# A change to a kernel

A Trainium2 kernel in raw Bass. Each change is traced through the code before it is run; then its result is given, and at the end why.

## The inputs

From the reference program:

~~~python
D_MODEL = 1024
BATCH = 1
SEQ = 256
DEPTH = 2
CTX_LEN = 256
GRID_W = 64
N_HEADS = 16
HEAD_DIM = D_MODEL // N_HEADS
D_FF = 2816
N_MIXERS = 2
NA_KH_MAX = 8
NA_KW = 16
NA_QC = 16
NA_KBW = 2 * NA_KW
CONV_W = 3
ROPE_BASE = 10000.0
N_MOD = 9
N_NA_LAYERS = (DEPTH + N_MIXERS - 1) // N_MIXERS
N_CONV_LAYERS = DEPTH // N_MIXERS
DN_ALPHA = (2.0 * DEPTH) ** 0.25
DN_BETA = (8.0 * DEPTH) ** -0.25
LN_EPS = 1e-6
N_META = 16
CHUNK = 128
PAD = CHUNK
ROPE_THETA = 10000.0
EPS = 1e-6
LB_FLOOR = 1e-30
RET_HEADS = 4
RET_DK = 128
RET_DV = 256
HG_HEADS = 8
HG_DK = 128
HG_DV = 128
DA_HEADS = 8
DA_DH = 64
DA_DV = 2 * DA_DH
N_BRANCH = 3
BRANCH_WIDTH = 1024
Q_BLOCK = 128
MASK_VALUE = -1e30
RET_QK_W = RET_HEADS * RET_DK
RET_V_W = RET_HEADS * RET_DV
HG_K_W = HG_HEADS * HG_DK
HG_V_W = HG_HEADS * HG_DV
DA_QK_W = DA_HEADS * 2 * DA_DH
DA_V_W = DA_HEADS * DA_DV
IN_WIDTH = sum(IN_SPLITS)
F32 = jnp.float32
_drawn_inputs = setup_inputs
def setup_inputs(seed=0):
    out = dict(first_inputs(seed))
    for name, value in second_inputs(seed + 1).items():
        if name != "x":
            out[name + "_2"] = value
    return out
def setup_inputs(seed=0):
    import zlib
    import numpy as np
    out = dict(_drawn_inputs(seed))
    spreads = {}
    factors = {'na_rpb': 26.951,
     'hg_lb_2': 13.119,
     'da_subln_g_2': 4.827,
     'norm_ffn_g_2': 2.842,
     'ffn_conv_b_2': 5.51,
     'norm_final_g_2': 8.114}
    for name, (base, spread) in spreads.items():
        noise = np.random.default_rng([zlib.crc32(name.encode()), seed]).standard_normal(out[name].shape)
        drawn = base * np.exp(spread * noise) if base else spread * noise
        out[name] = jnp.asarray(drawn.astype(out[name].dtype))
    for name, factor in factors.items():
        out[name] = (out[name] * factor).astype(out[name].dtype)
    return out
~~~

## The kernel

This version passes the check below. Parts that the changes do not touch are left out, as marked.

~~~python
from contextlib import ExitStack
import math
import numpy as np
import concourse.bass as bass
from concourse import mybir
F32 = mybir.dt.float32
F32R = mybir.dt.float32r
I32 = mybir.dt.int32
ALU = mybir.AluOpType
ACT = mybir.ActivationFunctionType
AX = mybir.AxisListType
P = 128
D = 1024
KT = D // P
F = 2816
FT = F // P
SEQ = 256
# ... lines 18 to 20 left out
T2 = N_META + SEQ
# ... lines 22 to 32 left out
GRID_W, GRID_H = 64, SEQ // 64
RH = 4
HH = 8
DH = 8
# ... lines 37 to 39 left out
TURN = 4
CHUNKS = ((0, 128), (128, 128), (256, 16))
# ... lines 42 to 94 left out
    for n, (t0, w) in enumerate(CHUNKS):
# ... lines 96 to 110 left out
def gemm_steps(w):
    steps = []
    def add(name, units, src, layer=0, t0=0, T=SEQ, kch=SHALLOW, unroll=False):
        steps.append(dict(name=name, units=units, src=src, layer=layer, t0=t0, T=T, kch=kch, unroll=unroll))
    def plain(ap, col0=0):
        v = ap.rearrange("(k p) n -> p k n", p=P)
        def src(u, k0, nk):
# ... lines 118 to 121 left out
    def paired(ap, first, second):
        v = ap.rearrange("(k p) n -> p k n", p=P)
        def src(u, k0, nk):
# ... lines 125 to 127 left out
    for layer in range(DEPTH):
        for r in range(3):
            T = T1 if (layer, r) == (0, 0) else SEQ
            if r != 1:
                half = 0 if r == 0 else 1
# ... lines 133 to 147 left out
    for layer in range(DEPTH):
# ... lines 149 to 173 left out
    U, S = 0, 0
# ... lines 175 to 186 left out
RPB_W = 128
def two_block_kernel(nc, w, tokens, meta, cols_d, const1_d, const2_d, rpb_d, rpb_skew, out_d):
    steps, n_chunks = gemm_steps(w)
    ctx = ExitStack()
    with ctx:
        def sem(name):
            return ctx.enter_context(nc.semaphore(name))
        base = 16512
        arena = nc.sbuf_usable_end - 64
        class Region:
            def __init__(self, at):
                self.at = at
            def take(self, name, shape, dt=F32):
                off = (self.at + 31) // 32 * 32
                size = 4 * int(np.prod(shape[1:]))
                self.at = off + size
                assert self.at <= arena, (name, self.at, arena)
                return nc.alloc_sbuf_tensor_at(name, shape, dt, offset=off)
        R = Region(base)
# ... lines 206 to 213 left out
        ones = R.take("ones", [P, P])
# ... lines 215 to 217 left out
        RS = R.take("RS", [P, 2, T1])
        epsc = R.take("epsc", [P, 2])
        dst = R.take("dst", [P, 4, 4])
        common_end = R.at
        A = Region(common_end)
# ... lines 223 to 250 left out
        NQ = A4.take("NQ", [P, KT, SEQ])
        NK = A4.take("NK", [P, KT, T1])
# ... lines 253 to 264 left out
        A5.at = max(A5.at, e1_end)
        con2 = Region(arena // 32 * 32 - 4 * NC2 - 32).take("con2", [P, NC2])
        B = Region(common_end)
        H = B.take("H", [P, KT, T2])
        NHh = B.take("NHh", [P, KT, T2], F32R)
        nhl_at = B.at
        NHl = B.take("NHl", [P, KT, T2], F32R)
        SQ = Region(nhl_at).take("SQ", [P, KT, T2])
        b_inner = B.at
        Y = B.take("Y", [P, KT, T2])
        oh_at = B.at
        OH = B.take("OH", [P, KT, T2], F32R)
# ... lines 277 to 285 stand in the diff
        assert B.at <= arena - 4 * NC2 - 96
        QB = Region(oh_at).take("QB", [P, KT, T2])
        QB1 = Region(x_at).take("QB1", [P, KT, T2])
        DEC = Region(x_at).take("DEC", [P, 3 * RH, T2])
# ... lines 290 to 296 stand in the diff
        G2L = B2.take("G2L", [P, FT, T2], F32R)
        CB = B2.take("CB", [P, 4, T2])
        SG2 = B2.take("SG2", [P, 4, T2])
        assert B2.at <= arena - 4 * NC2 - 96
        TN = Region(b_inner).take("TN", [P, KT, T2])
        PS = ctx.enter_context(nc.psum_tensor("PS", [P, 8, PW], F32))
# ... lines 303 to 314 left out
        s_free = sem("units_evacuated")
# ... lines 316 to 330 left out
        s_var = sem("square_sums")
# ... lines 332 to 401 left out
        def bc(ap, n):
            return bass.AP(ap.tensor, ap.offset, [ap.ap[0], [0, n], *ap.ap[1:]])
        def sm(name, c=0):
            names = ("ag", "ag_", "gate", "gate_", "xg", "xb", "ab", "ab_", "lbm0", "lbm1", "olb0", "olb1",
                     "sub", "lam", "t0", "t1", "t2", "t3")
            at = names.index(name + "_" * c) * KT
            return small[:, at:at + KT]
# ... lines 409 to 413 left out
        def bank(p, j, n=1):
# ... lines 415 to 421 left out
        def ones_sum(dst, src, n):
            for k in range(n):
                last = nc.tensor.matmul(dst, ones[:], src[:, k, :], start=(k == 0), stop=(k == n - 1))
            return last
# ... lines 426 to 458 left out
        s_rope2 = sem("roped")
# ... lines 460 to 462 left out
        s_rd = sem("ret_scores_decayed")
# ... lines 464 to 480 left out
        s_hf = sem("hg_forget_pairs")
        s_hr = sem("hg_right_exponents")
# ... lines 483 to 489 stand in the diff
        s_ot = sem("head_gated")
        s_oth = sem("head_high")
        s_tail_low = sem("head_low")
# ... lines 493 to 502 left out
        s_rxl = sem("rms_low_halves")
        s_meta = sem("meta_loaded")
# ... lines 505 to 562 stand in the diff
            if n:
                pe.wait_ge(s_vc, 3 * (3 * s["layer"] + s["values"]) + n)
            else:
                pe.wait_ge(s_free, s["U0"] + 2)
            for f in range(KT):
                last = nc.tensor.transpose(PS[0:wd, 4 + f // 4, (f % 4) * P:(f % 4 + 1) * P],
                                           src[:, f, t0:t0 + wd], ident)
            last.then_inc(s_vt, 1)
        def values_act(act, s, n):
            t0, wd = CHUNKS[n]
            act.wait_ge(s_vt, 3 * (3 * s["layer"] + s["values"]) + n + 1)
            nc.scalar.copy(VT[0:wd, n, :].rearrange("p (a t) -> p a t", a=2), PS[0:wd, 4:6, :]).then_inc(s_vc, 1)
        def rope_first(s):
            return 24 * s["layer"] + (8 if s["at"] == 7168 else 0)
        def rope_pe(pe, s, tiles, freed):
            first = rope_first(s)
            rot = cc("rot_d" if s["at"] == 7168 else "rot_r", P)
            pe.wait_ge(s_free, freed)
            for u in tiles:
                if first + u >= 2:
                    pe.wait_ge(s_rope1, first + u - 1)
                nc.tensor.matmul(PS[:, 6 + u % 2, 0:T2], rot, MI[:, u, :], start=True, stop=True).then_inc(s_rot, 1)
        def rope_dve(dve, s, tiles):
            first = rope_first(s)
            sin = cc("sin_d" if s["at"] == 7168 else "sin_r")
            for u in tiles:
# ... lines 589 to 600 stand in the diff
            for u in range(n):
                pool.wait_ge(s_rot, first + u + 1)
                nc.gpsimd.tensor_tensor(MI[:, u, :], MI[:, u, :], cos, ALU.mult).then_inc(s_ropec, 1)
        def ret_pe(pe, layer, U_end, early):
            pe.wait_ge(s_free, U_end + 2)
            u0, hh0 = 3 * RH * layer, tail_first(layer, 0)
            pe.wait_ge(s_rope2, 24 * layer + 8)
            pe.wait_ge(s_vc, 3 * (3 * layer + 1))
            for u in range(3 * RH):
                h, n = divmod(u, 3)
                t0, wd = CHUNKS[n]
                if u >= 4:
# ... lines 613 to 666 stand in the diff
                    dve.wait_ge(s_rs, u0 + 3 * h + n + 1)
                    nc.vector.scalar_tensor_tensor(ret_scores(h, n)[0:wd, t0:T2],
# ... lines 669 to 686 stand in the diff
            nc.tensor.matmul(PS[:, 6, 0:2], ones[:], sm("t0")[:, 0:2], start=True, stop=True).then_inc(s_lams, 1)
        def lambda_act(act, layer):
            act.wait_ge(s_lams, layer + 1)
            nc.scalar.activation(sm("t1")[:, 0:2], PS[:, 6, 0:2], ACT.Exp).then_inc(s_lame, 1)
        def lambda_products(layer):
            lp = COLS["lam"] + 4 * layer
            nc.vector.tensor_tensor(sm("t0")[:, 0:2], cols[:, lp:lp + 4:2], cols[:, lp + 1:lp + 4:2],
# ... lines 694 to 699 left out
            link(nc.vector.tensor_scalar(sm("sub")[:, 0:1], col("subln", layer), 1.0 - lambda_init, None, ALU.mult))
        def da_pe(pe, s, U_end, early):
            layer = s["layer"]
            pe.wait_ge(s_free, U_end + 2)
            u0, hh0 = DU * layer, tail_first(layer, 2)
            rope_pe(pe, s, (14, 15), U_end + 2)
            pe.wait_ge(s_vc, 3 * (3 * layer + 3))
            for t in range(DU + 7):
                if t < DU:
                    h, n = divmod(t, 3)
                    t0, wd = CHUNKS[n]
                    if t >= 2:
                        pe.wait_ge(s_dm, u0 + t - 1)
                    if n == 0:
                        pe.wait_ge(s_rope2, 24 * layer + 17 + h)
                    for m in range(2):
                        r = slice(64 * m, 64 * m + 64)
                        last = nc.tensor.matmul(PS[0:wd, 2 * (t % 2) + m, 0:t0 + wd], MI[r, h, t0:t0 + wd],
                                                MI[r, 8 + h, 0:t0 + wd], start=True, stop=True)
                    last.then_inc(s_ds, 1)
                if 6 <= t < DU + 6:
                    u = t - 6
                    h, n = divmod(u, 3)
# ... lines 723 to 732 stand in the diff
                        last.then_inc(s_o, 1)
                    if n != 2:
                        last.then_inc(s_dp, 1)
                if 4 <= t < DU + 4:
# ... lines 737 to 739 left out
                    pe.wait_ge(s_dw, u0 + u + 1)
                    if u:
                        pe.wait_ge(s_dc, u0 + u)
                    for c in range(n + 1):
                        k0, kw = CHUNKS[c]
                        last = nc.tensor.transpose(PS[0:kw, 4, c * P:c * P + wd], MG[0:wd, u % 2, k0:k0 + kw],
                                                   con1[0:wd, 0:wd])
# ... lines 747 to 759 stand in the diff
                    t0, wd = CHUNKS[n]
                    act.wait_ge(s_dt, u0 + u + 1)
                    if u >= 2:
                        hu, nu = divmod(u - 2, 3)
                        if nu == 2:
                            act.wait_ge(s_o, hh0 + hu + 1)
                        else:
                            act.wait_ge(s_dp, 2 * (DH * layer + hu) + nu + 1)
# ... lines 768 to 774 left out
                if 2 <= t < DU + 2:
                    u = t - 2
                    h, n = divmod(u, 3)
                    t0, wd = CHUNKS[n]
                    act.wait_ge(s_dx, u0 + u + 1)
                    for m in range(2):
                        e = MJ[0:wd, 2 * (u % 4) + m, 0:t0 + wd]
# ... lines 782 to 807 stand in the diff
                    t0, wd = CHUNKS[n]
                    dve.wait_ge(s_de, u0 + u + 1)
                    st = dst[0:wd, u % 4, :]
                    link(nc.vector.reciprocal(st[:, 2:4], st[:, 2:4]))
                    if u >= 2:
                        dve.wait_ge(s_dt, u0 + u - 1)
# ... lines 814 to 818 left out
                if 1 <= t <= DU:
# ... lines 820 to 822 left out
                    dve.wait_ge(s_ds, u0 + u + 1)
                    b = 2 * (u % 2)
                    c = 2 * (u % 4)
                    s = MJ[0:wd, c:c + 2, 0:t0 + wd]
                    if u >= 4:
                        dve.wait_ge(s_dw, u0 + u - 3)
                    mask = bc(con2[0:wd, C2["dmask"] + n * T2:C2["dmask"] + n * T2 + t0 + wd], 2)
                    nc.vector.scalar_tensor_tensor(s, PS[0:wd, b:b + 2, 0:t0 + wd], 64 ** -0.5, mask,
# ... lines 831 to 840 stand in the diff
                    early_split(1)
            early_gate(0)
# ... lines 843 to 848 stand in the diff
        ST = flat(CBT)[:, 0:2 * D].rearrange("p (n f) -> p n f", n=2)
        LEVEL_PE = 1 + 2 * NL
# ... lines 851 to 893 left out
        def hg_pe(pe, layer, U_end, early):
            pe.wait_ge(s_free, U_end + 2)
# ... lines 896 to 900 left out
            hg_scores(K_, Q_).then_inc(s_ht, 1)
# ... lines 902 to 915 left out
            for n in range(2):
                pe.wait_ge(s_ha, a + HA_KT + n + 1)
                for h in range(HH):
                    f = slice(h * P, (h + 1) * P)
                    last = nc.tensor.matmul(PS[:, 4 * (1 - n) + h // 4, (h % 4) * P:(h % 4 + 1) * P],
                                            KDT[:, n, f], VT[:, n, f], start=True, stop=True)
                last.then_inc(s_ht, 1)
# ... lines 923 to 951 stand in the diff
        HA_LEVEL = 1
        HA_KT = HA_LEVEL + NL + 2
        HAC = HA_KT + 2
        HPO = 2 + NL
        def hg_logs(act, layer):
            act.wait_ge(s_hf, 4 * (layer + 1))
            nc.scalar.activation(EX[:], EX[:], ACT.Ln)
            nc.scalar.activation(CBT, CBT, ACT.Ln).then_inc(s_ha, 1)
        def level_exps(act, layer, n):
# ... lines 961 to 964 left out
            nc.scalar.activation(e, e, ACT.Exp).then_inc(s_ha, 1)
        def hg_act(act, layer, early_split, early_gate):
# ... lines 967 to 972 left out
            nc.scalar.activation(sm("t0"), CBT[:, :, 2 * P - 1], ACT.Exp).then_inc(s_ha, 1)
            act.wait_ge(s_hd, d + HD_END + 1)
            nc.scalar.activation(EX[:, :, 0:2 * P], EX[:, :, 0:2 * P], ACT.Exp).then_inc(s_ha, 1)
            for n in range(2):
                act.wait_ge(s_ht, t + LEVEL_PE + n + 1)
                nc.scalar.copy(KDT[:, n, :].rearrange("p (a t) -> p a t", a=2),
                               PS[:, 2 * n:2 * n + 2, :]).then_inc(s_ha, 1)
# ... lines 980 to 1010 stand in the diff
            left_exponents(pool, layer, 0)
        def left_exponents(pool, layer, n):
# ... lines 1013 to 1020 left out
            nc.gpsimd.tensor_tensor(left, ref, cl, ALU.subtract).then_inc(s_hp, 1)
        def hg_pool(pool, layer):
# ... lines 1023 to 1027 left out
            nc.gpsimd.tensor_tensor(Q_, Q_, MJ[:], ALU.mult).then_inc(s_hp, 1)
# ... lines 1029 to 1080 left out
        def hg_dve(dve, link, layer, early_split, early_gate):
# ... lines 1082 to 1096 left out
            def pick_level(n, c):
# ... lines 1098 to 1104 left out
                for t0, wd, src in parts:
                    src = src.rearrange("p a (h t) -> p (a h) t", t=wd)
# ... lines 1107 to 1110 left out
            def end_exponents():
# ... lines 1112 to 1115 left out
                nc.vector.tensor_tensor(e2, ref, c2, ALU.subtract).then_inc(s_hd, 1)
# ... lines 1117 to 1132 left out
            nc.vector.tensor_tensor(k2, k2, EX[:, :, 0:2 * P], ALU.mult).then_inc(s_hd, 1)
# ... lines 1134 to 1136 left out
            nc.vector.tensor_copy(ST[:, 0, :].rearrange("p (a t) -> p a t", a=2), PS[:, 4:6, :]).then_inc(s_hd, 1)
            dve.wait_ge(s_hd, d + HD_END + 3)
            dve.wait_ge(s_ht, t + LEVEL_PE + 4)
            for h in range(HH):
                f = slice(h * P, (h + 1) * P)
                last = nc.vector.scalar_tensor_tensor(ST[:, 1, f], ST[:, 0, f], sm("t0")[:, h:h + 1],
                                                      PS[:, h // 4, (h % 4) * P:(h % 4 + 1) * P],
                                                      ALU.mult, ALU.add)
            last.then_inc(s_hd, 1)
            early_gate(1)
# ... lines 1147 to 1168 stand in the diff
            pe.wait_ge(s_mod, ADA // TURN)
            for n in range(4):
                if n >= 2:
# ... lines 1172 to 1176 left out
            for u in range(2 * KT):
                if u >= 2:
                    pe.wait_ge(s_nr1, u - 1)
                src = NQ if u < KT else NK
# ... lines 1181 to 1243 left out
        def na_dve(dve, link):
            a0, a1 = col("hg_lb", 0, KT), col("hg_lb", KT, KT)
            link(nc.vector.tensor_tensor(sm("t0"), a0, a1, ALU.max))
# ... lines 1247 to 1252 left out
            sin = con1[:, C1["sin"]:C1["sin"] + SEQ]
# ... lines 1254 to 1309 left out
        def rms_act(act, m):
            act.wait_ge(s_rsum, m + 1)
            nc.scalar.activation(RS[:, 0, 0:T2], PS[:, VAR_BANK, 0:T2], ACT.Ln, bias=epsc[:, 0:1],
                                 scale=1.0 / D).then_inc(s_rln, 1)
# ... lines 1314 to 1380 left out
        def _(pe):
# ... lines 1382 to 1384 left out
            def ada_part(n, c):
                t, x = divmod(n, TURN)
                if n < ADA_FIRST:
                    src = raw0[:, 4 * n + c]
                    if c == 0:
                        pe.wait_ge(s_raw0[n], 128)
                else:
                    A = 4 * (n - ADA_FIRST) + c
                    src = parts_at[part_slot[A]]
# ... lines 1394 to 1419 left out
            def early_chunk(s, x):
# ... lines 1421 to 1423 left out
                if c == 0:
                    pe.wait_ge(s_free, s["U0"] + u + (2 if s["n"] == 1 else 1))
# ... lines 1426 to 1431 left out
                        last = nc.tensor.matmul(PS[:, b + j, 0:T2], wl, xh, start=False, stop=(c == 1 and k == 3))
                last.then_inc(s_chunk, 1)
            for n_step, s in enumerate(steps):
# ... lines 1435 to 1442 stand in the diff
                    mh, ml = (XH, XL) if (s["layer"] == 0 and s["r"] == 1) else (GH, GL)
                elif name in ("store", "gate", "forget", "mgate", "conv"):
                    mh, ml = NHh, NHl
                elif name == "branch":
                    mh, ml = OH, OL
                elif name == "add":
                    mh, ml = (NHh, NHl) if len(s["kch"]) == 2 else (G2H, G2L)
                def rows_ready(u, c, k_end):
                    if not rolled(s) and u:
# ... lines 1452 to 1457 stand in the diff
                        pe.wait_ge(s_hl, s["hid0"] + 2 - FT + k_end)
                    if name == "add" and len(s["kch"]) == 2:
# ... lines 1460 to 1462 left out
                def gemm_unit(u, p, S, slot0):
                    kch = s["kch"]
                    for c, (k0, nk) in enumerate(kch):
                        pe.wait_ge(s_low, S + c + 5)
                        rows_ready(u, c, k0 + nk)
                        if c == 0:
                            pe.wait_ge(s_free, s["U0"] + u + 1)
# ... lines 1470 to 1483 left out
                def sum_pair(v):
                    pe.wait_ge(s_acc, 5 * (norms + 1))
                    nc.tensor.matmul(PS[:, SUM_BANK, 0:T], ones[:], row_acc(T), start=True, stop=False)
                    pe.wait_ge(s_free, s["U0"] + v + 3)
                    return ones_pair(SUM_BANK, X, T, v)
                U_end, nch = s["U0"] + s["units"], len(s["kch"])
# ... lines 1490 to 1508 left out
                if s.get("norm"):
                    sum_pair(3).then_inc(s_sum, 1)
                    if norms == 0:
                        pe.wait_ge(s_mod, sum(U is None or U + 1 < U_end for U in turn_unit))
# ... lines 1513 to 1524 left out
                if name == "v":
                    na_pe(pe, U_end)
# ... lines 1527 to 1533 stand in the diff
            def split_high(S, slot, nk):
                act.wait_ge(s_raw[slot], 8 * (S - slot) + 32)
                act.wait_ge(s_chunk, S + 1)
                nc.scalar.copy(high[:, slot, 0:nk, :], raw[:, slot, 0:nk, :]).then_inc(s_high, 1)
            def split_x_high(m):
                for k in range(0, KT, 2):
                    act.wait_ge(s_modd, KT * m + k + 2)
                    T = T1 if m < 2 else SEQ
                    nc.scalar.copy(XH[:, k:k + 2, 0:T], TQ[:, k:k + 2, 0:T]).then_inc(s_xh, 1)
            def residual_rows(m, T):
                for k in range(KT):
                    dst = X[:, k, 0:T] if m < 5 else H[:, k, N_META:T2]
                    nc.scalar.activation(dst, TC[:, k, 0:T], ACT.Identity, bias=sm("xb")[:, k:k + 1],
                                         scale=sm("xg")[:, k:k + 1]).then_inc(s_res, 1)
# ... lines 1548 to 1562 left out
            for n_step, s in enumerate(steps):
                name, T = s["name"], s["T"]
                def epilogue(u, p):
# ... lines 1566 to 1572 left out
                    elif name == "cgate":
                        act.wait_ge(s_chunk, done)
                        act.wait_ge(s_free, U + 1)
                        nc.scalar.copy(SG[:, p:p + 1, 0:T], bank(p, 0)[:, :, 0:T]).then_inc(s_act, 1)
# ... lines 1577 to 1581 left out
                    elif name == "forget":
                        act.wait_ge(s_chunk, done)
                        ps = bank(p, 0, 2)[:, :, 0:T]
                        nc.scalar.activation(MI[:, bass.ds(8 + 2 * u, 2), :], ps, ACT.Sigmoid).then_inc(s_act, 1)
                        nc.scalar.activation(MI[:, bass.ds(16 + 2 * u, 2), :], ps, ACT.Sigmoid,
                                             scale=-1.0).then_inc(s_act, 1)
                    elif name == "conv":
# ... lines 1589 to 1591 left out
                        for j in range(2):
                            ft = FT * j + u
                            nc.scalar.activation(CB[:, 2 * p + j:2 * p + j + 1, :], bank(p, j)[:, :, 0:T], ACT.Identity,
                                                 bias=col("conv_b", s["layer"] * 2 * FT + ft),
                                                 scale=col("conv_w", (3 * s["layer"] + 2) * 2 * FT + ft)
# ... lines 1597 to 1622 left out
                if name == "gate" and s["tile"] == 16:
# ... lines 1624 to 1636 left out
                if name == "gate" and s["tile"] == 32:
                    level_exps(act, s["layer"], 0)
                if s.get("norm"):
# ... lines 1640 to 1645 left out
                    nc.scalar.activation(RS[:, 0, 0:T], PS[:, VAR_BANK, 0:T], ACT.Ln, bias=epsc[:, 0:1],
                                         scale=1.0 / D).then_inc(s_ln, 1)
# ... lines 1648 to 1680 left out
        def _(dve):
            chain = [0]
            def link(ins):
                chain[0] += 1
                ins.then_inc(s_chain, 1)
                dve.wait_ge(s_chain, chain[0])
# ... lines 1687 to 1699 left out
            def columns(m):
                layer, r = divmod(m, 3)
                ng = (layer * 3 + r - 1) if m else None
                for c in range(2 if m < 2 else 1):
                    shift, scale, _ = vectors(m, c)
# ... lines 1705 to 1713 left out
                    link(nc.vector.tensor_scalar(sm("gate", c), vectors(m, c)[2], 0.5 if m % 3 != 1 else 1.0, None,
                                                 ALU.mult))
# ... lines 1716 to 1748 left out
            def ada_modulation(t):
# ... lines 1750 to 1752 left out
                bias = col("ada_b", 4 * TURN * t, 4 * TURN).rearrange("p (x j) -> p x j", j=4)
# ... lines 1754 to 1895 left out
                if name == "gate" and s["tile"] == 32:
# ... lines 1897 to 1912 left out
                if name == "gate" and s["tile"] == 32:
# ... lines 1914 to 1958 left out
        def _(pool):
# ... lines 1960 to 2002 left out
            for s in steps:
                U_end = s["U0"] + s["units"]
# ... lines 2005 to 2018 left out
                if s["name"] == "res" and s["layer"] == 0 and s["r"] == 0:
# ... lines 2020 to 2022 left out
                    for j in range(6):
                        pool.wait_ge(s_free, U_end + 3 + j)
                        for rp in range(2):
                            src = bass.AP(rpb_skew.tensor, (1 - rp + j) * RPB_W + GRID_W - 1,
# ... lines 2027 to 2074 left out
~~~

## The check

Each version is built for the chip and then run in the instruction-level simulator with its race detector on. The run must end, and the outputs must be finite and agree with the reference within bounds. A version can fail by a data race, a semaphore race, a deadlock, NaN or inf, wrong values, a read of memory that it has not written, or a refusal by the build. The simulator fills memory that was never written with NaN and refuses most reads of bytes that still belong to an earlier tile.

## Change 1, to the kernel above

~~~diff
--- before.py
+++ after.py
@@ -277,9 +277,7 @@
         ol_at = B.at
         OL = B.take("OL", [P, KT, T2], F32R)
         VT = B.take("VT", [P, 3, D])
-        sx_at = B.at
-        SX = B.take("SX", [P, 2, 2, T2])
-        SY = B.take("SY", [P, 2, 2, T2])
+        EX = B.take("EX", [P, KT, T2])
         MI = B.take("MI", [P, 24, T2])
         MJ = B.take("MJ", [P, 8, T2])
         MG = B.take("MG", [P, 8, T2])
@@ -290,7 +288,6 @@
         GR1 = Region(x_at + 4 * KT * T2).take("GR1", [P, 6, T2])
         GR2 = Region(con1_at + 4 * P).take("GR2", [P, 2, T2])
         GR = Region(x_at).take("GR", [P, KT, T2])
-        EX = Region(sx_at).take("EX", [P, KT, T2])
         AM = Region(ol_at).take("AM", [P, KT, T2])
         B2 = Region(b_inner)
         G2H = B2.take("G2H", [P, FT, T2], F32R)
@@ -483,7 +480,9 @@
         s_hq = sem("hg_operands")
         s_hk = sem("hg_scores_picked")
         s_o = sem("head_out")
+        s_oev = sem("head_gated_out")
         s_osq = sem("head_squared")
+        s_osum = sem("head_sum_copied")
         s_oms = sem("head_square_sum")
         s_oln = sem("head_log")
         s_ord = sem("head_rdev")
@@ -505,58 +504,56 @@
         ident = con1[:, 0:P]
         def tail_first(layer, n):
             return layer * 16 + (0, 4, 8)[n]
-        def tail_count(layer, n):
-            return layer * 16 + (4, 8, 16)[n]
+        def evac_first(layer, n):
+            return 8 * layer + (0, 4)[n]
+        def pair_first(layer, n):
+            return 12 * layer + 4 * n
+        def half_first(layer, n):
+            return 6 * layer + 2 * n
         def cc(name, w=T2, at=0):
             return con2[:, C2[name] + at:C2[name] + at + w]
-        def out_bank(n, h):
-            return (2, 4, 0)[h % 3] if n == 0 else 5 + h % 2
-        def tail_act_square(act, n, hh, h):
-            ne = 2 if n == 0 else 1
-            act.wait_ge(s_o, hh + 1)
-            if hh >= 2:
-                act.wait_ge(s_oms, hh - 1)
-            b = out_bank(n, h)
-            nc.scalar.activation(SX[:, hh % 2, 0:ne, :], PS[:, b:b + ne, 0:T2], ACT.Square).then_inc(s_osq, 1)
-        def tail_pe(pe, n, hh, h):
-            ne = 2 if n == 0 else 1
-            pe.wait_ge(s_osq, hh + 1)
-            if hh >= 1:
-                pe.wait_ge(s_oln, hh)
-            ones_sum(PS[:, 7, 0:T2], SX[:, hh % 2], ne).then_inc(s_oms, 1)
-        def tail_act_rdev(act, n, hh, h):
-            act.wait_ge(s_oms, hh + 1)
-            if hh >= 2:
-                act.wait_ge(s_ot, hh - 1)
-            rs = RS[:, hh % 2, 0:T2]
-            nc.scalar.activation(rs, PS[:, 7, 0:T2], ACT.Ln, bias=epsc[:, 0:1],
+        def ret_out_bank(h):
+            return (2, 4, 0, 6)[h]
+        def hg_out_bank(v):
+            return 2 * v
+        def head_rdev(n, half):
+            if n == 0:
+                return MJ[:, 2 * half:2 * half + 2, :]
+            return (MJ[:, 0:8, :] if n == 1 else MI[:, 16:24, :])[:, 4 * half:4 * half + 4, :]
+        def pair_rdev(n, v):
+            if n == 0:
+                return bc(MJ[:, v, :], 2)
+            return (MJ[:, 0:8, :] if n == 1 else MI[:, 16:24, :])[:, 2 * v:2 * v + 2, :]
+        def tail_logs(act, layer, n, half):
+            if n == 2:
+                act.wait_ge(s_osum, DH * layer + 4 * half + 4)
+                src = head_rdev(2, half)
+            else:
+                act.wait_ge(s_oms, tail_first(layer, n) + 2 * half + 2)
+                b, w_ = ((2, 0)[half], 2) if n == 0 else (4 * half, 4)
+                src = PS[:, b:b + w_, 0:T2]
+            nc.scalar.activation(head_rdev(n, half), src, ACT.Ln, bias=epsc[:, 0:1],
                                  scale=1.0 / (256 if n == 0 else 128)).then_inc(s_oln, 1)
-            act.wait_ge(s_oln, hh + 1)
+        def tail_exps(act, layer, n, half):
+            act.wait_ge(s_oln, half_first(layer, n) + half + 1)
+            rs = head_rdev(n, half)
             nc.scalar.activation(rs, rs, ACT.Exp, scale=-0.5).then_inc(s_ord, 1)
-        def tail_act_high(act, n, hh, h):
-            ne = 2 if n == 0 else 1
-            act.wait_ge(s_ot, hh + 1)
-            nc.scalar.copy(OH[:, h * ne:(h + 1) * ne, :], SY[:, hh % 2, 0:ne, :]).then_inc(s_oth, 1)
-        def tail_dve_gate(dve, link, n, hh, h):
-            ne = 2 if n == 0 else 1
-            b = out_bank(n, h)
-            dve.wait_ge(s_ord, hh + 1)
-            if h >= 2:
-                dve.wait_ge(s_tail_low, hh - 1)
-            rs, sy = RS[:, hh % 2, 0:T2], SY[:, hh % 2, 0:ne, :]
+        def tail_high(act, layer, n, v):
+            act.wait_ge(s_ot, pair_first(layer, n) + v + 1)
+            nc.scalar.copy(OH[:, 2 * v:2 * v + 2, :], EX[:, 2 * v:2 * v + 2, :]).then_inc(s_oth, 1)
+        def tail_scale(dve, layer, n, v):
+            dve.wait_ge(s_ord, half_first(layer, n) + v // 2 + 1)
+            y = EX[:, 2 * v:2 * v + 2, :]
             if n == 2:
-                nc.vector.scalar_tensor_tensor(sy[:, 0, :], PS[:, b, 0:T2], sm("sub")[:, 0:1], rs,
+                nc.vector.scalar_tensor_tensor(y, y, sm("sub")[:, 0:1], pair_rdev(2, v),
                                                ALU.mult, ALU.mult).then_inc(s_ot, 1)
             else:
-                link(nc.vector.tensor_tensor(sy, PS[:, b:b + ne, 0:T2], bc(rs, ne), ALU.mult))
-                gate = MI[:, 16 + 2 * h:18 + 2 * h, :] if n == 0 else MG[:, h:h + 1, :]
-                nc.vector.tensor_tensor(sy, sy, gate, ALU.mult).then_inc(s_ot, 1)
-        def tail_dve_low(dve, n, hh, h):
-            ne = 2 if n == 0 else 1
-            sy = SY[:, hh % 2, 0:ne, :]
-            dve.wait_ge(s_oth, hh + 1)
-            t = slice(h * ne, (h + 1) * ne)
-            nc.vector.tensor_tensor(OL[:, t, :], sy, OH[:, t, :].bitcast(F32), ALU.subtract).then_inc(s_tail_low, 1)
+                nc.vector.tensor_tensor(y, y, pair_rdev(n, v), ALU.mult).then_inc(s_ot, 1)
+        def tail_low(dve, layer, n, v):
+            dve.wait_ge(s_oth, pair_first(layer, n) + v + 1)
+            t = slice(2 * v, 2 * v + 2)
+            nc.vector.tensor_tensor(OL[:, t, :], EX[:, t, :], OH[:, t, :].bitcast(F32),
+                                    ALU.subtract).then_inc(s_tail_low, 1)
         def values_pe(pe, s, n):
             t0, wd = CHUNKS[n]
             src = (MI[:, 8:16, :], MJ, MI[:, 16:24, :])[s["values"]]
@@ -589,12 +586,12 @@
                 dve.wait_ge(s_rot, first + u + 1)
                 if u >= 2:
                     dve.wait_ge(s_rope2, first + u - 1)
-                nc.vector.tensor_tensor(SX[:, u % 2, 0, :], PS[:, 6 + u % 2, 0:T2], sin,
+                nc.vector.tensor_tensor(EX[:, u % 2, :], PS[:, 6 + u % 2, 0:T2], sin,
                                         ALU.mult).then_inc(s_rope1, 1)
             for u in tiles:
                 dve.wait_ge(s_rope1, first + u + 1)
                 dve.wait_ge(s_ropec, first + u + 1)
-                nc.vector.tensor_tensor(MI[:, u, :], MI[:, u, :], SX[:, u % 2, 0, :], ALU.add).then_inc(s_rope2, 1)
+                nc.vector.tensor_tensor(MI[:, u, :], MI[:, u, :], EX[:, u % 2, :], ALU.add).then_inc(s_rope2, 1)
         def rope_pool(pool, s, n):
             first = rope_first(s)
             cos = cc("cos_d" if s["at"] == 7168 else "cos_r")
@@ -613,54 +610,56 @@
                     pe.wait_ge(s_rd, u0 + u - 3)
                 nc.tensor.matmul(PS[0:wd, ret_bank(u), 0:T2 - t0], MI[:, 4 + h, t0:t0 + wd], MI[:, h, t0:T2],
                                  start=True, stop=True).then_inc(s_rs, 1)
+            def square_sum(h):
+                pe.wait_ge(s_osq, hh0 + h + 1)
+                ones_sum(PS[:, (2, 3, 0, 1)[h], 0:T2], MI[:, 8 + 2 * h:10 + 2 * h, :], 2).then_inc(s_oms, 1)
             for h in range(RH):
                 pe.wait_ge(s_rd, u0 + 3 * (h if h < 2 else RH - 1) + 3)
-                if h >= 3:
-                    pe.wait_ge(s_ot, hh0 + h - 2)
                 for e in range(2):
                     for n, (t0, wd) in enumerate(CHUNKS):
-                        last = nc.tensor.matmul(PS[:, out_bank(0, h) + e, t0:T2],
+                        last = nc.tensor.matmul(PS[:, ret_out_bank(h) + e, t0:T2],
                                                 VT[0:wd, n, h * 256 + e * P:h * 256 + (e + 1) * P],
                                                 ret_scores(h, n)[0:wd, t0:T2], start=(n == 0), stop=(n == 2))
                 last.then_inc(s_o, 1)
                 if h:
-                    if h == 1:
-                        pe.wait_ge(s_rd, u0 + 3 * RH)
-                    tail_pe(pe, 0, hh0 + h - 1, h - 1)
-            pe.wait_ge(s_ot, hh0 + 2)
+                    square_sum(h - 1)
             early(0)
-            tail_pe(pe, 0, hh0 + RH - 1, RH - 1)
+            square_sum(RH - 1)
             early(1)
-            pe.wait_ge(s_oln, hh0 + RH)
             early(2)
             early(3)
+            pe.wait_ge(s_oln, half_first(layer, 0) + 2)
         def ret_bank(u):
             return (0, 1, 6, 7)[u % 4]
         def ret_scores(h, n):
             return (MJ if h < 2 else MG)[:, 3 * (h % 2) + n, :]
         def ret_act(act, layer, early_split, early_gate):
-            hh0 = tail_first(layer, 0)
-            for h in range(RH + 2):
-                if h < RH:
-                    tail_act_square(act, 0, hh0 + h, h)
-                if h >= 2:
-                    tail_act_high(act, 0, hh0 + h - 2, h - 2)
-                if 1 <= h <= RH:
-                    tail_act_rdev(act, 0, hh0 + h - 1, h - 1)
-                if h == RH:
-                    early_split(0)
-            for u in range(2):
-                early_gate(u)
-                early_split(2 * u + 1)
-                if u == 0:
-                    early_split(2)
+            for h in range(RH):
+                act.wait_ge(s_oev, evac_first(layer, 0) + h + 1)
+                b = ret_out_bank(h)
+                nc.scalar.activation(MI[:, 8 + 2 * h:10 + 2 * h, :], PS[:, b:b + 2, 0:T2],
+                                     ACT.Square).then_inc(s_osq, 1)
+            tail_logs(act, layer, 0, 0)
+            early_split(0)
+            tail_logs(act, layer, 0, 1)
+            tail_exps(act, layer, 0, 0)
+            tail_exps(act, layer, 0, 1)
+            early_split(1)
+            early_gate(0)
+            tail_high(act, layer, 0, 0)
+            early_split(2)
+            tail_high(act, layer, 0, 1)
+            tail_high(act, layer, 0, 2)
+            early_gate(1)
+            tail_high(act, layer, 0, 3)
+            early_split(3)
         def ret_decays(act, layer):
             for h in range(RH):
                 nc.scalar.activation(DEC[:, 3 * h:3 * h + 3, :],
                                      cc("gap", 3 * T2).rearrange("p (n t) -> p n t", n=3), ACT.Exp,
                                      scale=math.log1p(-2.0 ** (-5.0 - h))).then_inc(s_dec, 1)
         def ret_dve(dve, link, layer, early_split, early_gate):
-            u0, hh0 = 3 * RH * layer, tail_first(layer, 0)
+            u0 = 3 * RH * layer
             dve.wait_ge(s_dec, RH * (layer + 1))
             for h in range(RH):
                 for n, (t0, wd) in enumerate(CHUNKS):
@@ -669,18 +668,26 @@
                                                    PS[0:wd, ret_bank(3 * h + n), 0:T2 - t0], P ** -0.5,
                                                    DEC[0:wd, 3 * h + n, t0:T2],
                                                    ALU.mult, ALU.mult).then_inc(s_rd, 1)
-            for h in range(RH + 1):
-                if h < RH:
-                    tail_dve_gate(dve, link, 0, hh0 + h, h)
-                else:
-                    early_split(0)
-                if h:
-                    tail_dve_low(dve, 0, hh0 + h - 1, h - 1)
-            for u in range(2):
-                early_gate(u)
-                early_split(2 * u + 1)
-                if u == 0:
-                    early_split(2)
+            hh0 = tail_first(layer, 0)
+            for h in range(RH):
+                dve.wait_ge(s_o, hh0 + h + 1)
+                b = ret_out_bank(h)
+                nc.vector.tensor_tensor(EX[:, 2 * h:2 * h + 2, :], PS[:, b:b + 2, 0:T2],
+                                        MI[:, 16 + 2 * h:18 + 2 * h, :], ALU.mult).then_inc(s_oev, 1)
+            early_split(0)
+            tail_scale(dve, layer, 0, 0)
+            tail_scale(dve, layer, 0, 1)
+            early_split(1)
+            early_gate(0)
+            tail_scale(dve, layer, 0, 2)
+            tail_low(dve, layer, 0, 0)
+            early_split(2)
+            tail_scale(dve, layer, 0, 3)
+            tail_low(dve, layer, 0, 1)
+            tail_low(dve, layer, 0, 2)
+            early_gate(1)
+            tail_low(dve, layer, 0, 3)
+            early_split(3)
         DU = 3 * DH
         def lambda_pe(pe, layer):
             pe.wait_ge(s_lamp, layer + 1)
@@ -723,10 +730,10 @@
                     t0, wd = CHUNKS[n]
                     pe.wait_ge(s_dc, u0 + u + 1)
                     if n == 0 and h >= 2:
-                        pe.wait_ge(s_ot, hh0 + h - 1)
+                        pe.wait_ge(s_osq, hh0 + h - 1)
                     for c in range(n + 1):
                         k0, kw = CHUNKS[c]
-                        last = nc.tensor.matmul(PS[:, out_bank(2, h), t0:t0 + wd], VT[0:kw, c, h * P:(h + 1) * P],
+                        last = nc.tensor.matmul(PS[:, 5 + h % 2, t0:t0 + wd], VT[0:kw, c, h * P:(h + 1) * P],
                                                 flat(MG[0:kw, 2 + 2 * (u % 2):4 + 2 * (u % 2), :])[:, c * P:c * P + wd],
                                                 start=(c == 0), stop=(c == n))
                     if n == 2:
@@ -747,13 +754,16 @@
                     last.then_inc(s_dt, 1)
                 if t >= 7 and (t - 7) % 3 == 2:
                     h = (t - 7) // 3
-                    tail_pe(pe, 2, hh0 + h, h)
+                    pe.wait_ge(s_osq, hh0 + h + 1)
+                    if h:
+                        pe.wait_ge(s_osum, DH * layer + h)
+                    ones_sum(PS[:, 7, 0:T2], MI[:, 16 + h:17 + h, :], 1).then_inc(s_oms, 1)
                 if t in (25, 26, 28, 29):
                     pe.wait_ge(s_dm, u0 + DU)
                     early((25, 26, 28, 29).index(t))
         def da_act(act, layer, early_split, early_gate):
             u0, hh0 = DU * layer, tail_first(layer, 2)
-            for t in range(DU + 9):
+            for t in range(DU + 8):
                 if 5 <= t < DU + 5:
                     u = t - 5
                     h, n = divmod(u, 3)
@@ -782,26 +792,36 @@
                         last = nc.scalar.activation(e, e, ACT.Exp, bias=dst[0:wd, u % 4, m:m + 1],
                                                     accum_out=dst[0:wd, u % 4, 2 + m:3 + m])
                     last.then_inc(s_de, 1)
-                if t >= 7 and (t - 7) % 3 == 2 and t < DU + 7:
-                    tail_act_square(act, 2, hh0 + (t - 7) // 3, (t - 7) // 3)
-                if t >= 8 and (t - 8) % 3 == 2:
-                    tail_act_rdev(act, 2, hh0 + (t - 8) // 3, (t - 8) // 3)
-                if t >= 9 and (t - 9) % 3 == 2:
-                    tail_act_high(act, 2, hh0 + (t - 9) // 3, (t - 9) // 3)
+                if t >= 7 and (t - 7) % 3 == 2:
+                    h = (t - 7) // 3
+                    act.wait_ge(s_o, hh0 + h + 1)
+                    nc.scalar.copy(EX[:, h, :], PS[:, 5 + h % 2, 0:T2])
+                    nc.scalar.activation(MI[:, 16 + h, :], PS[:, 5 + h % 2, 0:T2], ACT.Square).then_inc(s_osq, 1)
                 if t == 28:
                     early_split(0)
                 if t == 29:
                     early_split(1)
-                if t == 31:
+                if t == 30:
                     early_gate(0)
                     early_split(2)
-            early_gate(1)
+                if t == 31:
+                    early_gate(1)
+                if t >= 8 and (t - 8) % 3 == 2:
+                    h = (t - 8) // 3
+                    act.wait_ge(s_oms, hh0 + h + 1)
+                    nc.scalar.copy(MI[:, 16 + h, :], PS[:, 7, 0:T2]).then_inc(s_osum, 1)
             early_split(3)
+            for half in range(2):
+                tail_logs(act, layer, 2, half)
+            for half in range(2):
+                tail_exps(act, layer, 2, half)
+            for v in range(4):
+                tail_high(act, layer, 2, v)
         def da_dve(dve, link, s, early_split, early_gate):
             layer = s["layer"]
-            u0, hh0 = DU * layer, tail_first(layer, 2)
+            u0 = DU * layer
             rope_dve(dve, s, (14, 15))
-            for t in range(DU + 11):
+            for t in range(DU + 6):
                 if 3 <= t < DU + 3:
                     u = t - 3
                     h, n = divmod(u, 3)
@@ -831,10 +851,6 @@
                                                    ALU.mult, ALU.add).then_inc(s_dm, 1)
                     dve.wait_ge(s_dm, u0 + u + 1)
                     nc.vector.tensor_reduce(dst[0:wd, u % 4, 0:2], s, AX.X, ALU.max, negate=True).then_inc(s_dx, 1)
-                if t >= 10 and (t - 10) % 3 == 2:
-                    tail_dve_low(dve, 2, hh0 + (t - 10) // 3, (t - 10) // 3)
-                if t >= 9 and (t - 9) % 3 == 2:
-                    tail_dve_gate(dve, link, 2, hh0 + (t - 9) // 3, (t - 9) // 3)
                 if t == 28:
                     early_split(0)
                 if t == 29:
@@ -843,6 +859,12 @@
             early_split(2)
             early_gate(1)
             early_split(3)
+            tail_scale(dve, layer, 2, 0)
+            tail_scale(dve, layer, 2, 1)
+            for v in range(4):
+                tail_low(dve, layer, 2, v)
+                if v < 2:
+                    tail_scale(dve, layer, 2, v + 2)
         NL = len(LEVELS)
         Q_, CBT, K_ = MI[:, 0:8, :], MI[:, 8:16, :], MI[:, 16:24, :]
         KDT = flat(QB[:])[:, 0:2 * D].rearrange("p (n f) -> p n f", n=2)
@@ -923,29 +945,33 @@
             pe.wait_ge(s_hd, d + HDV)
             pe.wait_ge(s_hp, p + HPO)
             u0 = tail_first(layer, 1)
-            for u in range(HH // 2 + 2):
-                if u < HH // 2:
-                    if u >= 2:
-                        pe.wait_ge(s_ot, u0 + u - 1)
-                    for h in (2 * u, 2 * u + 1):
-                        f = slice(h * P, (h + 1) * P)
-                        for n, (t0, wd) in enumerate(CHUNKS):
-                            out = PS[:, 2 * (u % 2) + h % 2, t0:t0 + wd]
-                            last = nc.tensor.matmul(out, VT[0:wd, n, f], AM[0:wd, h, t0:t0 + wd], start=True,
-                                                    stop=(n == 0))
-                            if n:
-                                last = nc.tensor.matmul(out, ST[:, n - 1, f], Q_[:, h, t0:t0 + wd], start=False,
-                                                        stop=True)
-                    last.then_inc(s_o, 1)
-                if 1 <= u <= HH // 2:
-                    v = u - 1
-                    pe.wait_ge(s_osq, u0 + v + 1)
-                    if v:
-                        pe.wait_ge(s_oln, u0 + v)
-                    for x in range(2):
-                        last = nc.tensor.matmul(PS[:, 4 + x, 0:T2], ones[:], SX[:, v % 2, x, :],
-                                                start=True, stop=True)
-                    last.then_inc(s_oms, 1)
+            def outs(v):
+                if v == 3:
+                    pe.wait_ge(s_free, U_end + 4)
+                for h in (2 * v, 2 * v + 1):
+                    f = slice(h * P, (h + 1) * P)
+                    for n, (t0, wd) in enumerate(CHUNKS):
+                        out = PS[:, hg_out_bank(v) + h % 2, t0:t0 + wd]
+                        last = nc.tensor.matmul(out, VT[0:wd, n, f], AM[0:wd, h, t0:t0 + wd], start=True,
+                                                stop=(n == 0))
+                        if n:
+                            last = nc.tensor.matmul(out, ST[:, n - 1, f], Q_[:, h, t0:t0 + wd], start=False,
+                                                    stop=True)
+                last.then_inc(s_o, 1)
+            def square_sums(v):
+                pe.wait_ge(s_osq, u0 + v + 1)
+                for x in range(2):
+                    last = nc.tensor.matmul(PS[:, hg_out_bank(v) + x, 0:T2], ones[:], QB[:, 2 * v + x, :],
+                                            start=True, stop=True)
+                last.then_inc(s_oms, 1)
+            outs(0)
+            outs(1)
+            outs(2)
+            square_sums(0)
+            outs(3)
+            for v in range(1, 4):
+                square_sums(v)
+            pe.wait_ge(s_oln, half_first(layer, 1) + 1)
         HD_CB = 1
         HD_END = HD_CB
         HDV = HD_END + 4
@@ -980,31 +1006,18 @@
             early_gate(1)
             early_split(0)
             early_split(1)
-            u0 = tail_first(layer, 1)
-            for u in range(HH // 2 + 2):
-                if u < HH // 2:
-                    act.wait_ge(s_o, u0 + u + 1)
-                    if u >= 2:
-                        act.wait_ge(s_oms, u0 + u - 1)
-                    b = 2 * (u % 2)
-                    nc.scalar.activation(SX[:, u % 2, :, :], PS[:, b:b + 2, 0:T2], ACT.Square).then_inc(s_osq, 1)
-                if u >= 2:
-                    v = u - 2
-                    act.wait_ge(s_ot, u0 + v + 1)
-                    nc.scalar.copy(OH[:, 2 * v:2 * v + 2, :], SY[:, v % 2, :, :]).then_inc(s_oth, 1)
-                if 1 <= u <= HH // 2:
-                    v = u - 1
-                    act.wait_ge(s_oms, u0 + v + 1)
-                    if v >= 2:
-                        act.wait_ge(s_ot, u0 + v - 1)
-                    rs = MJ[:, 2 * (v % 2):2 * (v % 2) + 2, :]
-                    nc.scalar.activation(rs, PS[:, 4:6, 0:T2], ACT.Ln, bias=epsc[:, 0:1],
-                                         scale=1.0 / P).then_inc(s_oln, 1)
-                    act.wait_ge(s_oln, u0 + v + 1)
-                    nc.scalar.activation(rs, rs, ACT.Exp, scale=-0.5).then_inc(s_ord, 1)
-                if u == HH // 2:
-                    early_split(2)
-                    early_split(3)
+            for v in range(4):
+                act.wait_ge(s_oev, evac_first(layer, 1) + v + 1)
+                b = hg_out_bank(v)
+                nc.scalar.activation(QB[:, 2 * v:2 * v + 2, :], PS[:, b:b + 2, 0:T2], ACT.Square).then_inc(s_osq, 1)
+            tail_logs(act, layer, 1, 0)
+            early_split(2)
+            tail_logs(act, layer, 1, 1)
+            tail_exps(act, layer, 1, 0)
+            tail_exps(act, layer, 1, 1)
+            early_split(3)
+            for v in range(4):
+                tail_high(act, layer, 1, v)
         def hg_pool_first(pool, layer, U_end):
             pool.wait_ge(s_free, U_end + 2)
             nc.gpsimd.memset(AM[:], 0.0).then_inc(s_hp, 1)
@@ -1147,22 +1160,21 @@
             early_split(0)
             early_split(1)
             u0 = tail_first(layer, 1)
-            for u in range(HH // 2 + 1):
-                if u < HH // 2:
-                    dve.wait_ge(s_ord, u0 + u + 1)
-                    if u >= 2:
-                        dve.wait_ge(s_tail_low, u0 + u - 1)
-                    b, x, sy = 2 * (u % 2), 2 * (u % 2), SY[:, u % 2, :, :]
-                    link(nc.vector.tensor_tensor(sy, PS[:, b:b + 2, 0:T2], MJ[:, x:x + 2, :], ALU.mult))
-                    nc.vector.tensor_tensor(sy, sy, MG[:, 2 * u:2 * u + 2, :], ALU.mult).then_inc(s_ot, 1)
-                if u:
-                    v = u - 1
-                    dve.wait_ge(s_oth, u0 + v + 1)
-                    nc.vector.tensor_tensor(OL[:, 2 * v:2 * v + 2, :], SY[:, v % 2, :, :],
-                                            OH[:, 2 * v:2 * v + 2, :].bitcast(F32),
-                                            ALU.subtract).then_inc(s_tail_low, 1)
+            for v in range(4):
+                dve.wait_ge(s_o, u0 + v + 1)
+                b = hg_out_bank(v)
+                nc.vector.tensor_tensor(EX[:, 2 * v:2 * v + 2, :], PS[:, b:b + 2, 0:T2],
+                                        MG[:, 2 * v:2 * v + 2, :], ALU.mult).then_inc(s_oev, 1)
             early_split(2)
+            tail_scale(dve, layer, 1, 0)
+            tail_scale(dve, layer, 1, 1)
+            tail_low(dve, layer, 1, 0)
             early_split(3)
+            tail_scale(dve, layer, 1, 2)
+            tail_low(dve, layer, 1, 1)
+            tail_scale(dve, layer, 1, 3)
+            tail_low(dve, layer, 1, 2)
+            tail_low(dve, layer, 1, 3)
         NU = 4 * KT
         def na_pe(pe, U_end):
             pe.wait_ge(s_free, U_end + 2)
@@ -1435,8 +1447,6 @@
                 name, T, t0 = s["name"], s["T"], s["t0"]
                 if name == "res" and s["layer"] == 0 and s["r"] == 1:
                     pe.wait_ge(s_no_low, KT)
-                if name == "branch":
-                    pe.wait_ge(s_tail_low, tail_count(s["layer"], s["n"]))
                 if name in ("glu", "q", "k", "v", "cgate"):
                     mh, ml = XH, XL
                 elif name == "res":
@@ -1452,6 +1462,8 @@
                         return
                     if name in ("glu", "q", "cgate"):
                         pe.wait_ge(s_xl, 2 * norms + c + 1)
+                    if name == "branch":
+                        pe.wait_ge(s_tail_low, pair_first(s["layer"], s["n"]) + 2 * c + 2)
                     if s.get("after_rms"):
                         pe.wait_ge(s_rxl, 2 * rmss + c - 1)
                     if len(s["kch"]) > 2:
@@ -1527,7 +1539,6 @@
                 if "mixer" in s:
                     (ret_pe, hg_pe, da_pe)[s["mixer"]](pe, s if s["mixer"] == 2 else s["layer"], U_end,
                                                        lambda x: early_chunk(steps[n_step + 1], x))
-                    pe.wait_ge(s_ot, tail_count(s["layer"], s["mixer"]))
         @block.scalar
         def _(act):
             norms = rmss = 0
~~~

### Trace

1. Hunks in order.
 - Buffers: `SX`, `SY` and `sx_at` go; `EX` is taken in their place.
 - Semaphores: `s_oev` and `s_osum` are added.
 - Helpers: `out_bank` and the per-head tails become `tail_logs/exps/high/scale/low`, with `evac_first`, `pair_first` and `half_first`.
 - Rope scratch becomes `EX[:, u % 2, :]`.
 - Retention: out banks (2,4,0,6), squares in `MI[8:16]`, sums in banks 2,3,0,1, rdev in `MJ`.
 - DA: ACT copies outputs to `EX`, squares to `MI[16+h]`, sums from bank 7 to `MI[16+h]`; loops shorten and early gates move.
 - HG: out banks 0,2,4,6, squares in `QB`, sums in the out banks, rdev in `MJ[0:8]`.
 - Branch: one wait on `tail_count` becomes per-chunk waits; the closing `s_ot` wait on PE goes.

2. Space. `SX`+`SY` is 2·(2·2·T2)=8·T2 floats; `EX` is KT·T2=8·T2. `MI` and everything after keep their offsets. The old `EX` already lay on those bytes.

3. Counts per layer. `s_o`, `s_osq`, `s_oms`: 4+4+8=16, matching `tail_first`. `s_ot`, `s_oth`, `s_tail_low`: 4 pairs × 3 = 12, matching `pair_first`. `s_oln`, `s_ord`: 2×3=6, matching `half_first`. `s_oev`: 8. `s_osum`: 8 = DH. For layer 1 DA the pair base is 20, which is 12+8. Each has a single incrementing engine.

4. Retention banks. Is head 2 written to banks 0,1 while DVE still reads scores there? For h=2 and 3 PE waits `u0 + 3*(RH-1)+3` = 12, every score. Heads 0 and 1 use banks 2-5, which `ret_bank` never names. `square_sum(0)` overwrites bank 2 after `s_osq` 1; that square itself waited `s_oev` 1, so DVE and ACT are both finished. Sum 1 goes to bank 3 (head 0 again), sums 2 and 3 to banks 0,1 after `s_osq` 3.

5. Early chunks during retention. Their bank formula is left out. The old order let chunk 0 run with banks 0-3 and 7 live after heads 0,1 were gated, and released chunks 2 and 3 after `s_oln`; that points to 4,5 then 6,7. Now `early(0)` follows `s_osq` 3, freeing 4,5. `early(2)` follows `s_osq` 4, freeing 6,7. Logs read only 2,3 and 0,1, and PE ends on both `s_oln`.

6. Retention storage. `MI[8:16]` held the value rows; PE waited `s_vc` for their transposes before any output. `MJ[0:2]` held scores of head 0: `tail_logs(0)` needs `s_oms` 2, issued after heads 0-2's outputs. Matmuls complete in program order, as the Trainium skill's tensor engine page states. The broadcast `bc(MJ[:, v, :], 2)` gives head v its own rdev.

7. Same-engine read after write: DVE `tail_scale` reads `EX` that DVE wrote, and the old `link` is gone. The Trainium skill's vector engine page says the drain does not make this safe. The chain is `s_oev` → square → `s_osq` → sum → `s_oms` → Ln → `s_oln` → Exp → `s_ord`, which `tail_scale` waits on. For half 0 it covers pairs 0,1; for half 1, all four. `tail_low` reads scaled `EX` behind `s_oth`, which follows `s_ot`.

8. Retention queue order. ACT: squares 0-3, logs 0, split 0, logs 1, exps, split 1, gate 0, high 0, split 2, high 1, 2, gate 1, high 3, split 3. DVE: multiplies 0-3, split 0, scale 0, 1, split 1, gate 0, scale 2, low 0, split 2, scale 3, low 1, 2, gate 1, low 3, split 3. ACT's high 2 needs `s_ot` 3, and DVE gives scale 2 before waiting for anything later than ACT's high 0. No circle. PE reaches sum 3 after `early(0)`, whose weights were split earlier.

9. HG banks. `outs(3)` writes 6,7 after `s_free >= U_end + 4`, both early gate units evacuated; the `n == 1` rule in `early_chunk` (+2) fits one bank pair for them. DVE and ACT issue both early gates before their tails, so the wait can be met. Banks 4,5 held the state product; DVE copies it before HDV. Old sums also went there after the same waits.

10. HG aliasing. `QB` lies on `OH`, and `AM` on `OL`. Could `tail_high(0)` overwrite squares that PE still reads? ACT reaches it only after `tail_logs(1)`, so `s_oms` 4, all sums. `tail_low(0)` overwrites `AM` after that, and `outs(3)` precedes `square_sums(1)` on PE. `KDT` in `QB` was read by matmuls before any `s_o`. `MJ` was read by pool before HPO.

11. HG exit. PE waits only `s_oln` half 0 (banks 0-3); half 1 reads 4-7. DA's early chunks wait only for the score banks 0-3, and rope and transposes use 4-7 beside GEMMs, so ordinary units appear to sit in 0-3. The exact `bank` lines are left out. Branch rows then wait for `s_tail_low`, past both logs.

12. DA, last trips. ACT t=30: head 7 copied and squared after `s_o` (PE t=29). Then gate 0 and split 2 use chunks from PE t≤28. t=31: gate 1 uses PE t=29's chunk, then the sum copy waits `s_oms` 8. PE t=30 needs `s_osq` 8 (ACT t=30, issued before its gate) and `s_osum` 7 (ACT t=28). PE t=27 needs `s_osum` 6 from ACT t=25. No cycle.

13. DA memory. Head h reuses bank 5+h%2 after `s_osq hh0+h-1`, head h-2's square; the `EX` copy precedes that square on ACT's strict FIFO. Rope's `EX[0:2]` scratch is read by DVE before its score operations that feed `s_o`. `MI[16:24]` values were transposed behind `s_vc`. Sum copy overwrites `MI[16+h]` after `s_oms`. Logs wait `s_osum` 4 and 8; in-place Ln then Exp are linked by `s_oln`.

14. Branch. `rows_ready` waits pair 2c+2: c=0 needs tiles 0-3, c=1 needs 0-7, consistent with four-tile chunks in `early_chunk`. Operands are legal: one PSUM input on DVE, ACT reads of four banks, GpSimd untouched.

15. Weighing. No fault follows from the printed lines. The riskiest access is DVE's in-place scaling of `EX`, closed by `dve.wait_ge(s_ord, half_first(layer, n) + v // 2 + 1)`. The remaining doubt is the unseen bank formula around HG's exit. The forecast is a pass.

Verdict before the run: it passes the check (chance of passing: 80 in 100).

### Result

The version passed the check. It also gave the right result on a Trainium2 chip.

## Why change 1 passed

A near version failed with a data race:

~~~text
PsumBankConflict: PSUM bank conflict (core 0): Activation READ(PS) and the earlier DVE READ(PS) both use PSUM bank 2, partitions 0-31, and nothing orders them: the earlier instruction is DVE instruction #1071 and engine Activation is only synchronized with DVE instructions through #1066.
Prior Instruction I-23917 : DVE TensorTensor wait:S[head_out]>=1 out=[dt.float32@EX_103_set:[[2176, 128], [1, 544]]] in=[dt.float32@PS_set+1024:[[4096, 128], [512, 2], [1, 272]], dt.float32@MI_104_set+4352:[[6528, 128], [1, 544]]] op=AluOpType.mult  update:S[head_gated_out]++1
[cut]
~~~

From that version to this one:

~~~diff
--- before.py
+++ after.py
@@ -611,8 +611,6 @@
                 nc.tensor.matmul(PS[0:wd, ret_bank(u), 0:T2 - t0], MI[:, 4 + h, t0:t0 + wd], MI[:, h, t0:T2],
                                  start=True, stop=True).then_inc(s_rs, 1)
-            ev0 = evac_first(layer, 0)
             def square_sum(h):
                 pe.wait_ge(s_osq, hh0 + h + 1)
-                pe.wait_ge(s_oev, ev0 + (1 if h < 2 else h + 1))
                 ones_sum(PS[:, (2, 3, 0, 1)[h], 0:T2], MI[:, 8 + 2 * h:10 + 2 * h, :], 2).then_inc(s_oms, 1)
             for h in range(RH):
@@ -629,6 +627,4 @@
             square_sum(RH - 1)
             early(1)
-            pe.wait_ge(s_oev, ev0 + RH)
-            pe.wait_ge(s_osq, hh0 + RH)
             early(2)
             early(3)
@@ -639,7 +635,6 @@
             return (MJ if h < 2 else MG)[:, 3 * (h % 2) + n, :]
         def ret_act(act, layer, early_split, early_gate):
-            hh0 = tail_first(layer, 0)
             for h in range(RH):
-                act.wait_ge(s_o, hh0 + h + 1)
+                act.wait_ge(s_oev, evac_first(layer, 0) + h + 1)
                 b = ret_out_bank(h)
                 nc.scalar.activation(MI[:, 8 + 2 * h:10 + 2 * h, :], PS[:, b:b + 2, 0:T2],
@@ -950,5 +945,5 @@
             pe.wait_ge(s_hd, d + HDV)
             pe.wait_ge(s_hp, p + HPO)
-            u0, ev0 = tail_first(layer, 1), evac_first(layer, 1)
+            u0 = tail_first(layer, 1)
             def outs(v):
                 if v == 3:
@@ -966,5 +961,4 @@
             def square_sums(v):
                 pe.wait_ge(s_osq, u0 + v + 1)
-                pe.wait_ge(s_oev, ev0 + v + 1)
                 for x in range(2):
                     last = nc.tensor.matmul(PS[:, hg_out_bank(v) + x, 0:T2], ones[:], QB[:, 2 * v + x, :],
@@ -1013,7 +1007,6 @@
             early_split(0)
             early_split(1)
-            u0 = tail_first(layer, 1)
             for v in range(4):
-                act.wait_ge(s_o, u0 + v + 1)
+                act.wait_ge(s_oev, evac_first(layer, 1) + v + 1)
                 b = hg_out_bank(v)
                 nc.scalar.activation(QB[:, 2 * v:2 * v + 2, :], PS[:, b:b + 2, 0:T2], ACT.Square).then_inc(s_osq, 1)
~~~

The place most easily broken is the double read of each retention and HG head output in PSUM. DVE multiplies it by the gate into `EX` after `s_o`, and ACT squares the same banks. What keeps them apart is `act.wait_ge(s_oev, evac_first(layer, 0) + h + 1)`, since `s_oev` is incremented by that DVE multiply.

The near version had `act.wait_ge(s_o, hh0 + h + 1)` there, so both engines started from the same PE increment. Its message shows this: DVE instruction #1071 waits `S[head_out]>=1`, reads `PS_set+1024` (bank 2, 512 fp32 per bank) with the gate at `MI_104_set+4352` (row 16 of 272), and updates `head_gated_out`. That is retention head 0 of layer 0. The Activation reader is not named beyond "Activation READ(PS)"; it is likely the square.

The deciding rule is in the message and in the Trainium skill's PSUM page: two different engines on one bank and quadrant collide when nothing orders them, ScalarE-read with VectorE-read included.

`hg_act` got the same change. The PE waits on `s_oev` could then go from `square_sum` and `square_sums`, because `s_osq` now implies `s_oev`. The printed message does not reach the HG pair of the near form.

The trace in hindsight. Step 4 decided it, only in part: "that square itself waited `s_oev` 1, so DVE and ACT are both finished". It used this to clear PE's overwrite of bank 2 and never asked whether ACT and DVE may read one bank together, the risk the near run exposed. Step 7 walks the same chain for `EX`, and step 15 names `EX` scaling as riskiest. Steps 5, 9 and 11 lean on bank formulas that are left out; the pass agrees with their guess about early chunks and the HG exit, for the run made.

To carry over. When a change makes a second engine read a PSUM bank that another engine also reads, check that one read waits on the other's completion, not only that both wait on the matmul.
